# A change to a kernel

A Trainium2 kernel in raw Bass. Each change is traced through the code before it is run; then its result is given, and at the end why.

## The inputs

From the reference program:

~~~python
D_MODEL = 1024
BATCH = 1
SEQ = 128
DEPTH = 2
DEC_BATCH = 1
DEC_SEQ = 512
PAST_LEN = 128
GRID_W = 64
N_EVEN = (DEPTH + 1) // 2
N_ODD = DEPTH // 2
NORM_EPS = 1e-6
GDN_HEADS = 4
GDN_DK = 128
GDN_DV = 128
GDN_CONV_W = 5
GDN_CHUNK = 64
HY_CH = 512
HY_ORDER = 2
HY_CONV_W = 3
HY_EMB = 33
HY_BANDS = (HY_EMB - 1) // 2
HY_FILTER_HIDDEN = 64
HY_DECAY_TARGET = 1e-2
HY_SHORT_DECAY_PCT = 0.3
HY_LONG_DECAY_PCT = 1.5
GQA_HEADS = 4
GQA_KV_HEADS = 2
GQA_HEAD_DIM = 128
MLA_HEADS = 4
MLA_Q_RANK = 256
MLA_KV_RANK = 128
MLA_NOPE_DIM = 128
MLA_ROPE_DIM = 64
MLA_V_DIM = 128
ROPE_THETA = 10000.0
Q_BLOCK = 128
GDN_QK_W = GDN_HEADS * GDN_DK
GDN_W = GDN_HEADS * GDN_DV
EVEN_SPLITS = (GDN_QK_W, GDN_QK_W, GDN_W, 2 * GDN_HEADS, 2 * GDN_HEADS, GDN_W, HY_CH, HY_CH, HY_CH, HY_CH)
EVEN_IN = sum(EVEN_SPLITS)
EVEN_MIX = GDN_W + HY_CH
GQA_W = GQA_HEADS * GQA_HEAD_DIM
GQA_KV_W = GQA_KV_HEADS * GQA_HEAD_DIM
MLA_W = MLA_HEADS * MLA_V_DIM
ODD_IN = sum(ODD_SPLITS)
~~~

The reference program's inputs, by name, type and shape:

~~~text
x_prompt: float32 [1, 128, 1024]
x_sample: float32 [1, 512, 1024]
state_gdn_fwd: float32 [1, 1, 4, 128, 128]
state_gdn_bwd: float32 [1, 1, 4, 128, 128]
cache_gqa_k: float32 [1, 1, 128, 2, 128]
cache_gqa_v: float32 [1, 1, 128, 2, 128]
cache_mla_ckv: float32 [1, 1, 128, 128]
cache_mla_kpe: float32 [1, 1, 128, 64]
c: float32 [1, 1024]
c_ctx: float32 [1024]
mod_w: float32 [2, 1024, 3072]
mod_b: float32 [2, 3072]
pre_norm_g: float32 [2, 1024]
post_norm_g: float32 [2, 1024]
even_in_w: float32 [1, 1024, 4112]
gdn_conv_w: float32 [1, 5, 1536]
gdn_a_log: float32 [1, 2, 4]
gdn_dt_bias: float32 [1, 2, 4]
gdn_norm_g: float32 [1, 128]
hyena_conv_w: float32 [1, 3, 1536]
hyena_conv_b: float32 [1, 1536]
hyena_ffn_w1: float32 [1, 33, 64]
hyena_ffn_b1: float32 [1, 64]
hyena_ffn_w2: float32 [1, 64, 64]
hyena_ffn_b2: float32 [1, 64]
hyena_ffn_w3: float32 [1, 64, 2048]
hyena_sin_freq: float32 [1, 2, 64]
hyena_bias: float32 [1, 2, 512]
even_out_w: float32 [1, 1024, 1024]
odd_in_w: float32 [1, 1024, 2496]
gqa_q_norm_g: float32 [1, 128]
gqa_k_norm_g: float32 [1, 128]
mla_q_norm_g: float32 [1, 256]
mla_q_up: float32 [1, 256, 768]
mla_kv_norm_g: float32 [1, 128]
mla_kv_up: float32 [1, 128, 1024]
odd_out_w: float32 [1, 1024, 1024]
~~~

## The kernel

This version passes the check below. Parts that the changes do not touch are left out, as marked.

~~~python
import math
from contextlib import ExitStack
import numpy as np
import concourse.bass as bass
from concourse import mybir
F32 = mybir.dt.float32
I32 = mybir.dt.int32
ALU = mybir.AluOpType
ACT = mybir.ActivationFunctionType
AXX = mybir.AxisListType.X
P = 128
D = 1024
KD = D // P
LS, LP = 512, 128
NT = (LS + LP) // P
TS = LS // P
TP = TS
TOK = LS + LP
H = 4
CH = 512
EPS = 1e-6
BANKS = 8
Q0, K0, V0, AB0, ZG0, HV0, HX10, HX20, HG0 = 0, 512, 1024, 1536, 1552, 2064, 2576, 3088, 3600
GQ0, GK0, GG0, MQ0, MG0 = 0, 512, 1024, 1536, 1984
RQ, RKV, ROPE = 256, 128, 64
WC = 256
WSLOTS = 3
# ... lines 28 to 34 left out
EARLY = [(0, j) for j in range(8)]
LATE = [(1, j) for j in range(8)] + [(0, j) for j in range(8, 12)]
LAST = [(1, j) for j in range(8, 12)]
def row(which):
    return ("row%d.%d" % which, 1)
def col(which):
    return ("col%d.%d" % which, 1)
# ... lines 42 to 44 left out
FILLS = [("film", 2), ("vectors", 2), ("film2", 2), ("filt0", 2 * NT), row((0, 0)), ("filt1", 2 * NT),
# ... lines 46 to 51 left out
    + [("tr_hx", NT), ("fft0", 10), ("hx21", 3), ("hg0", 3), ("fft0_back", 5), ("fft1", 10), ("hg1", 3),
       ("in_q0", 3), ("fft1_back", 5)] + with_two("in_q1", 10) + [
# ... lines 54 to 56 left out
         ("inv0", CHAINS[0]), ("inv0_0", 3 * CHAINS[0]), ("keys2", 2), ("inv0_1", 3 * CHAINS[0]), ("keys3", 2),
         ("inv0_2", 2 * CHAINS[0]), ("keys4", 2), ("in_z0", 3),
         ("inv1", CHAINS[1]), ("inv1_0", 3 * CHAINS[1]), ("inv1_1", 3 * CHAINS[1]), ("inv1_2", 2 * CHAINS[1]),
# ... lines 60 to 68 stand in the diff
         ("sample", 4), ("sample", 5), ("sample", 6), ("sample", 7), ("prompt", 4)]
def fill_starts(fills):
    start, at = {}, 0
# ... lines 72 to 102 left out
NORM_ORDER = [TP, 1, 2, 0, 3]
def constants():
# ... lines 105 to 119 left out
    half = np.arange(P) + 0.5
# ... lines 121 to 132 left out
        tt = np.linspace(0.0, 1.0, n, dtype=f32)[:, None]
# ... lines 134 to 141 left out
    for width in (128, ROPE):
        r = width // 2
        half = r // 2
# ... lines 145 to 153 left out
def program(nc, a, out, consts):
    start = fill_starts(FILLS)
    ctx = ExitStack()
    with ctx:
        def sb(name, shape, dt=F32):
            return ctx.enter_context(nc.sbuf_tensor(name, shape, dt))
        def sem(name):
            return ctx.enter_context(nc.semaphore(name))
        ps = ctx.enter_context(nc.psum_tensor("ps", [P, BANKS, 512], F32))
        ctx.enter_context(nc.allow_non_contiguous_dma("small parameter vectors"))
        hT = sb("hT", [P, KD, TOK])
        mix = sb("mix", [P, 8, TOK])
        wring = sb("wring", [P, WSLOTS, KD, WC])
# ... lines 167 to 186 left out
        ostat = ab[:, :, :].rearrange("p t c -> p (t c)").rearrange("p (a t c) -> p a t c", a=2, t=NT)
        eps = sb("eps", [P, 3])
        phase = sb("phase", [P, 28704])
        def view(at, *shape):
            n = int(np.prod(shape))
            v = phase[:, at:at + n]
            if len(shape) == 1:
                return v
            names = "abcd"[:len(shape)]
            return v.rearrange(f"p ({' '.join(names)}) -> p {' '.join(names)}",
                               **{k: s for k, s in zip(names, shape)})
# ... lines 198 to 207 left out
        pflat = pad[:, :, :].rearrange("p s n -> p (s n)")
# ... lines 209 to 254 left out
        rr, vn, S, Sp = dec[0], dec[1], gm0[0], gm0[1]
        diag0 = hflat[:, 0:2048].rearrange("p (n c) -> p n c", c=P)
        y_l = [view(7680, NT, D), view(0, NT, D)]
        gb_l = [view(12800, 2, D), view(17152, 2, D)]
        diag1 = view(5120, 8, P)
        xn = view(23040, NT, D)
        ztm, v_all = view(0, NT, 5, WC), view(6400, NT + 1, WC)
        rope, g_rows = view(7936, TS, 384), view(9472, 3, P)
        q_up, kv_up = view(9856, 2, 768), view(11392, 1024)
        c_k, c_ckv, c_kpe = view(12416, 2 * P), view(12672, P), view(12800, ROPE)
        oq, ok = view(13056, H, TOK), view(15616, 2, TOK + P)
        mqT, ckvT = view(17152, 2, TOK), view(18432, TOK + P)
# ... lines 267 to 278 stand in the diff
        rows_in = sem("rows_in")
        film_in = sem("film_in")
        film2_in = sem("film2_in")
# ... lines 282 to 293 left out
        odd_in = sem("odd_in")
# ... lines 295 to 336 left out
        diag_ready = sem("diag_ready")
        ysq_ready = sem("ysq_ready")
# ... lines 339 to 345 stand in the diff
        cache_out = sem("cache_out")
        wide_zero = sem("wide_zero")
# ... lines 348 to 354 left out
        row_f = {which: start[row(which)[0]] for which in EARLY + LATE + LAST}
        col_f = {which: start[col(which)[0]] for which in EARLY + LATE + LAST}
        turned_f = [start["hT0"] + n for n in range(2 * NT)], \
            [start["hT1.%d" % (n // 2)] + n % 2 for n in range(2 * NT)]
# ... lines 359 to 366 stand in the diff
        def bank(f):
            return ps[:, f % BANKS, :]
        def wait_full(eng, f):
            eng.wait_ge(bank_full[f % BANKS], f // BANKS + 1)
        def wait_free(eng, f):
            if f >= BANKS:
                eng.wait_ge(bank_free[f % BANKS], f // BANKS)
        def wait_drained(eng, f):
            eng.wait_ge(bank_free[f % BANKS], f // BANKS + 1)
        def full(f):
            return bank_full[f % BANKS]
# ... lines 378 to 386 stand in the diff
            return slice(t * P, t * P + P) if t < TS else slice(CMP, CMP + P)
        def halves(ap, b):
            return ap.rearrange("p (h n two b) -> p h n two b", h=H, two=2, b=b)
        def chunk_list():
            lst = []
            mod = a["mod_w"]
            even, odd = a["even_in_w"][0], a["odd_in_w"][0]
            def modulation_chunk(which):
                return (mod[which[0]], WC * which[1], WC, row_f[which])
            lst += [modulation_chunk(which) for which in EARLY]
            late = [modulation_chunk(which) for which in LATE]
            columns = [c0 + WC * half for c0 in (HV0, HX10, HX20) for half in range(2)]
            for n, f in enumerate(hy_rows):
                lst.append((even, columns[n], WC, f + 2))
                if n < 5:
                    lst += [late.pop(0), late.pop(0)]
            for half, f in enumerate(hy_gates):
                lst.append((even, HG0 + WC * half, WC, f + 2))
            for j, f in enumerate(qkv_f):
                lst.append((even, (Q0, K0, V0)[j // 2] + WC * (j % 2), WC, f + 2))
                if j == 1:
                    lst += late
            lst.append((even, ZG0 + WC, WC, start["in_z1"] + 2))
# ... lines 410 to 421 stand in the diff
        chunks = chunk_list()
        chunk_of = {}
        for i, ch in enumerate(chunks):
            chunk_of[ch[3]] = i
        z1_at = chunk_of[start["in_z1"] + 2]
        slot_of = [i % WSLOTS for i in range(len(EARLY))]
        evens = 0
        for _, _, _, last in chunks[len(EARLY):z1_at - 4]:
            if last in row_f.values():
                slot_of.append(1)
            else:
                slot_of.append((2, 0)[evens % 2])
# ... lines 434 to 440 stand in the diff
            w3_in = a["hyena_ffn_w3"][0].rearrange("k (o s c) -> k o s c", o=2, s=2)
            for half in range(2):
                for sign in range(2):
                    sp.dma_start(w3[64 * half:64 * half + 64, :, sign, :], w3_in[:, :, half, :]).then_inc(tap_in, 16)
            r1 = rows[:, 0:128]
            sp.dma_start(r1[80:88, :], a["c"].rearrange("l (r c) -> (l r) c", c=P)).then_inc(cond_in, 16)
            sp.dma_start(r1[88:96, :], a["c_ctx"].rearrange("(r c) -> r c", c=P)).then_inc(cond_in, 16)
            def load_chunk(i):
# ... lines 449 to 454 stand in the diff
                sp.dma_start(wchunk(i)[:, :, 0:n], w[:, c0:c0 + n].rearrange("(k p) n -> p k n", p=P))\
                  .then_inc(w_landed[slot_of[i]], 16)
            sp.dma_start(window[:, 0:TS, :], consts["k_window"].rearrange("(t p) n -> p t n", p=P)).then_inc(window_in, 16)
            sp.dma_start(window[:, TP, :], consts["k_window_p"]).then_inc(window_in, 16)
            sp.dma_start(skip_rows[0:1, :], a["hyena_bias"].rearrange("l o c -> l (o c)")).then_inc(window_in, 16)
            load_chunk(0)
            sp.dma_start(dft, consts["k_dft"].rearrange("(t p) n -> p t n", p=P)).then_inc(dft_in, 16)
            sp.dma_start(dneg, consts["k_dneg"]).then_inc(dft_in, 16)
            sp.dma_start(dft_p, consts["k_dft_p"]).then_inc(dft_in, 16)
            load_chunk(1)
            load_chunk(2)
            sp.dma_start(x[:, 0:TS, :], a["x_sample"][0].rearrange("(t p) d -> p t d", p=P)).then_inc(x_in, 16)
            sp.dma_start(x[:, TP, :], a["x_prompt"][0]).then_inc(x_in, 16)
            for i in range(3, len(chunks)):
                load_chunk(i)
            for t in range(NT):
                sp.wait_ge(x_ready, NT + t + 1)
                dst = out["y_sample"][0, toks(t), :] if t < TS else out["y_prompt"][0]
                sp.dma_start(dst, x[:, t, :]).then_inc(y_stored, 16)
            sp.wait_ge(y_stored, 16 * NT)
        @block.gpsimd
        def _(pool):
            steps = [0]
            def chained(ins):
                steps[0] += 1
                ins.then_inc(pool_step, 1)
                pool.wait_ge(pool_step, steps[0])
            nc.gpsimd.memset(one[:, :], 1.0).then_inc(const_ok, 1)
            nc.gpsimd.memset(eps[:, 0:1], EPS).then_inc(const_ok, 1)
            nc.gpsimd.memset(eps[:, 1:2], EPS * P).then_inc(const_ok, 1)
# ... lines 485 to 550 left out
            def root_heads(n):
                pool.wait_ge(oss_ready, n + 1)
                st = slice(4 * NORM_ORDER[n], 4 * NORM_ORDER[n] + 4)
# ... lines 554 to 579 left out
            pool.dma_start(x[:, 0:TS, :], a["x_sample"][0].rearrange("(t p) d -> p t d", p=P)).then_inc(xback_in, 16)
            pool.dma_start(x[:, TP, :], a["x_prompt"][0]).then_inc(xback_in, 16)
# ... lines 582 to 589 left out
            pool.dma_start(v_all[:, NT, :], a["cache_gqa_v"][0, 0].rearrange("t h d -> t (h d)")).then_inc(odd_in, 16)
            pool.dma_start(rope, consts["k_rope"].rearrange("(t p) n -> p t n", p=P)).then_inc(odd_in, 16)
            for n, nm in enumerate(("gqa_q_norm_g", "gqa_k_norm_g", "mla_kv_norm_g")):
                pool.dma_start(g_rows[:, n, :], a[nm].broadcast_to([P, P])).then_inc(odd_in, 16)
            pool.dma_start(q_up, a["mla_q_up"][0].rearrange("(k p) n -> p k n", p=P)).then_inc(odd_in, 16)
            pool.dma_start(kv_up, a["mla_kv_up"][0]).then_inc(odd_in, 16)
# ... lines 596 to 602 stand in the diff
            pool.wait_ge(wide_zero, 2)
            pool.wait_ge(onorm_ready, NT)
            wait_drained(pool, in_f[5][NT - 1])
            pool.dma_start(out["new_gqa_k"][0, 0].rearrange("t h d -> t (h d)"), ztm[:, TP, 2, :]).then_inc(stored, 16)
            pool.dma_start(out["new_gqa_v"][0, 0].rearrange("t h d -> t (h d)"), v_all[:, TP, :]).then_inc(stored, 16)
            pool.dma_start(out["new_mla_ckv"][0, 0], ztm[:, TP, 4, 0:RKV]).then_inc(stored, 16)
            pool.dma_start(out["new_mla_kpe"][0, 0], ztm[:, TP, 4, RKV:RKV + ROPE]).then_inc(stored, 16)
# ... lines 610 to 612 left out
            wait_full(pool, start["tr_att"] + 3 * NT - 1)
# ... lines 614 to 623 left out
        def _(act):
            steps = [0]
            def chained(ins):
                steps[0] += 1
                ins.then_inc(act_step, 1)
                act.wait_ge(act_step, steps[0])
# ... lines 630 to 643 left out
            act.dma_start(pos_rows[0:33, LS:TOK], consts["k_pos_p"]).then_inc(film_in, 16)
# ... lines 645 to 655 left out
            def take_film(layer):
                act.wait_ge(col_ready, layer + 1)
                for n, (c0, c1) in enumerate(((0, LS), (LS, TOK))):
# ... lines 659 to 662 left out
                    nc.scalar.activation(h2[:, c0:c1], bank(f)[:, 0:c1 - c0], ACT.Identity,
                                         scale=film_w[:, 258 + layer:259 + layer],
                                         bias=film_w[:, 262 + layer:263 + layer]).then_inc(film_ready, 1)
# ... lines 666 to 668 left out
            def take_modulation_rows(which):
                for group in (EARLY, LATE):
                    if which in group[2:]:
                        wait_full(act, col_f[group[group.index(which) - 2]])
                f = row_f[which]
                wait_full(act, f)
                nc.scalar.activation(rows_at[which], bank(f)[:, 0:WC], ACT.Copy).then_inc(free(f), 1)
# ... lines 676 to 720 left out
            def modulate_x(layer, places):
                for n in places:
                    t = NORM_ORDER[n] if layer == 1 else n
                    f = turned_f[layer][2 * n]
                    wait_full(act, f)
                    if n == 0:
                        act.wait_ge(acol_ready, layer + 1)
                    for k in range(4):
                        c = 0 if t < TS else 1
                        ins = nc.scalar.activation(hT[:, k, toks(t)], bank(f)[:, k * P:k * P + P],
                                                   ACT.Identity, bias=modc_l[layer][:, k, c:c + 1],
                                                   scale=acol_l[layer][:, k, c:c + 1])
                    ins.then_inc(free(f), 1)
            modulate_x(0, range(NT))
            def take_gates(f, m0):
                for m in range(2):
                    wait_full(act, f + m)
                    nc.scalar.activation(mix[:, m0 + m, 0:LS], bank(f + m), ACT.Silu).then_inc(free(f + m), 1)
                wait_full(act, f + 2)
                nc.scalar.activation(mix[:, m0:m0 + 2, LS:TOK],
                                     bank(f + 2)[:, 0:2 * P].rearrange("p (m n) -> p m n", m=2), ACT.Silu)\
                    .then_inc(free(f + 2), 1)
# ... lines 743 to 835 left out
            for n, g in enumerate(inv_groups):
# ... lines 837 to 846 left out
                for l in range(len(LEVELS) - 1):
                    for m, (t, d) in enumerate(chains):
                        f = g["levels"][l] + 2 * nch + m
                        wait_full(act, f)
                        nc.scalar.activation(Uinv[:, 2 * t + d, :], bank(f), ACT.Copy).then_inc(free(f), 1)
# ... lines 852 to 880 left out
            def take_output(layer, j, t, f):
                y = y_l[layer]
                wait_full(act, f)
                nc.scalar.activation(y[:, t, WC * j:WC * j + WC], bank(f)[:, 0:WC], ACT.Copy).then_inc(free(f), 1)
# ... lines 885 to 891 left out
            for n, t in enumerate(NORM_ORDER):
                for j in range(4):
                    take_output(0, j, t, out_f[0][4 * n + j])
                    if n >= 1 and j == 1:
                        square_x(1, NORM_ORDER[n - 1])
                if n >= 1:
                    act.wait_ge(sq_ready, NT + n)
                square_output(0, n, t, out_f[0][4 * n + 3])
                if n in (2, 3):
# ... lines 901 to 931 stand in the diff
                    f += 1
                    wait_full(act, f)
                    nc.scalar.activation(ok[:, :, toks(t)], bank(f)[:, 0:2 * P].rearrange("p (h c) -> p h c", h=2),
                                         ACT.Copy)
                    for k in range(2):
                        ins = nc.scalar.activation(mqT[:, k, toks(t)], bank(f)[:, (2 + k) * P:(3 + k) * P], ACT.Copy,
                                                   scale=vec1[:, 97 + k:98 + k])
# ... lines 939 to 942 left out
                    nc.scalar.activation(kpT[0:ROPE, toks(t)], bank(f)[0:ROPE, P:2 * P], ACT.Copy).then_inc(free(f), 1)
# ... lines 944 to 950 left out
            for n, dst in ((0, qnT),):
                for h in range(H):
                    f = start["q_nope"] + h
                    wait_full(act, f)
                    nc.scalar.activation(dst[:, h, 0:LS], bank(f), ACT.Copy).then_inc(free(f), 1)
# ... lines 956 to 959 left out
            for t in range(NT):
                f = start["q_pe"] + t
                wait_full(act, f)
                nc.scalar.activation(qpe[:, t, :], bank(f)[:, 0:WC], ACT.Copy).then_inc(free(f), 1)
            for h in range(H):
                f = start["k_nope"] + h
                wait_full(act, f)
                nc.scalar.activation(knT[:, h, 0:LS], bank(f), ACT.Copy).then_inc(free(f), 1)
            for g in range(2):
                f = start["k_nope"] + H + g
                wait_full(act, f)
                nc.scalar.activation(knT[:, 2 * g:2 * g + 2, LS:TOK + P],
                                     bank(f).rearrange("p (h c) -> p h c", h=2), ACT.Copy).then_inc(free(f), 1)
            for t in range(NT + 1):
                f = start["v_up"] + t
                wait_full(act, f)
                nc.scalar.activation(vm[:, t, :], bank(f), ACT.Copy).then_inc(free(f), 1)
# ... lines 977 to 981 left out
            def exponentials(u):
                kind, h = UNITS[u]
                scale = (P if h < 4 else P + ROPE) ** -0.5
# ... lines 985 to 989 left out
                for g in range(4):
                    act.wait_ge(max_ready, 4 * u + g + 1)
                    keys = slice(LS, 640) if kind == "sample" else slice(0, P)
                    if kind == "sample":
                        nc.scalar.activation(prob[u % 2][:, g, 0:LS], bank(f + 1 + g), ACT.Exp, scale=scale,
                                             bias=nmax[:, u % 2, g:g + 1], accum_out=ssum[:, u % 2, 0, g:g + 1])\
                            .then_inc(free(f + 1 + g), 1)
                    ins = nc.scalar.activation(prob[u % 2][:, g, keys], bank(f)[:, g * P:g * P + P], ACT.Exp,
                                               scale=scale, bias=nmax[:, u % 2, g:g + 1],
                                               accum_out=ssum[:, u % 2, 1, g:g + 1])
# ... lines 1000 to 1021 left out
        def _(pe):
            def mm(o, l, r, first=True, last=True):
                return nc.tensor.matmul(o, l, r, start=first, stop=last)
# ... lines 1025 to 1037 left out
            def gather_modulation(which):
                f = row_f[which]
                wait_free(pe, f)
                pe.wait_ge(scond_ready, 2)
                i = chunk_of[f]
                wait_chunk(pe, i)
                for k in range(KD):
                    q = 32 * (k % 4)
                    ins = nc.tensor.matmul(bank(f)[q:q + 32, 0:WC], scond[:, k, :], wchunk(i)[:, k, :],
                                           start=k < 4, stop=k >= 4, tile_position=(0, q))
                ins.then_inc(full(f), 1)
            def turn_modulation(which):
                f = col_f[which]
                wait_free(pe, f)
                wait_drained(pe, row_f[which])
                for m in range(2):
                    ins = nc.tensor.transpose(bank(f)[:, m * P:m * P + P], rows_at[which][:, m * P:m * P + P], idn)
                ins.then_inc(full(f), 1)
# ... lines 1056 to 1134 left out
            def project_cm(f, pair=()):
                i = chunk_of[f + 2]
                wait_chunk(pe, i)
                w = wchunk(i)
                for m in range(2):
                    wait_free(pe, f + m)
                    for k in range(KD):
                        ins = mm(bank(f + m), w[:, k, m * P:m * P + P], hT[:, k, 0:LS], k == 0, k == KD - 1)
                    ins.then_inc(full(f + m), 1)
                    if waiting:
                        turn_modulation(waiting.pop())
                    if m == 0 and pair:
                        gather_modulation(pair[0])
                        waiting.append(pair[0])
                if f == hy_rows[0]:
                    for n in range(2):
                        wait_drained(pe, turned_f[0][2 * TP + n])
                wait_free(pe, f + 2)
                for m in range(2):
                    for k in range(KD):
                        ins = mm(bank(f + 2)[:, m * P:m * P + P], w[:, k, m * P:m * P + P], hT[:, k, LS:TOK],
                                 k == 0, k == KD - 1)
                ins.then_inc(full(f + 2), 1)
                if pair:
                    gather_modulation(pair[1])
                    waiting.append(pair[1])
# ... lines 1161 to 1420 left out
            def turn_xn(n):
                pe.wait_ge(xn_ready, NT + n + 1)
                t = NORM_ORDER[n]
                for g in range(2):
                    turn4(turned_f[1][2 * n + g], lambda k: xn[:, t, (4 * g + k) * P:(4 * g + k + 1) * P])
            def project_tm(j, n):
                w = WC if j < 5 else RKV + ROPE
                f, t = in_f[j][n], NORM_ORDER[n]
                i = chunk_of[in_f[j][NT - 1]]
                wait_chunk(pe, i)
                if j == 0:
                    for g in range(2):
                        wait_drained(pe, turned_f[1][2 * n + g])
                wait_free(pe, f)
                for k in range(KD):
                    ins = mm(bank(f)[:, 0:w], hT[:, k, toks(t)], wchunk(i)[:, k, 0:w], k == 0, k == KD - 1)
                ins.then_inc(full(f), 1)
            pe.wait_ge(hy_done, 5)
            for n, t in enumerate(NORM_ORDER):
                wait_drained(pe, tr_o_f[n])
                for j in range(4):
                    project_out(j, t, out_f[0][4 * n + j])
                if n == 0:
                    for i in range(1, NT):
# ... lines 1445 to 1462 stand in the diff
                    pe.wait_ge(onorm_ready, t + 1)
                    turn4(f, lambda h: ztm[:, t, h // 2, (h % 2) * P:(h % 2) * P + P])
                    turn4(f + 1, lambda h: ztm[:, t, 2 + h // 2, (h % 2) * P:(h % 2) * P + P])
                    wait_free(pe, f + 2)
                    nc.tensor.transpose(bank(f + 2)[:, 0:P], ztm[:, t, 4, 0:P], idn)
                    nc.tensor.transpose(bank(f + 2)[0:ROPE, P:2 * P], ztm[:, t, 4, P:P + ROPE], idn)\
                        .then_inc(full(f + 2), 1)
                else:
                    pe.wait_ge(odd_in, 160)
# ... lines 1472 to 1475 left out
                    nc.tensor.transpose(bank(f)[0:ROPE, 3 * P:4 * P], c_kpe, idn).then_inc(full(f), 1)
            wait_drained(pe, start["tr_att"] + 3 * NT)
# ... lines 1478 to 1583 left out
        def _(dve):
            steps = [0]
            def chained(ins):
                steps[0] += 1
                ins.then_inc(dve_step, 1)
                dve.wait_ge(dve_step, steps[0])
            tt, ts, stt = nc.vector.tensor_tensor, nc.vector.tensor_scalar, nc.vector.scalar_tensor_tensor
# ... lines 1591 to 1597 left out
            hi = float(np.float32(np.round(two_pi * 1024) / 1024))
            lo = two_pi - hi
            dve.wait_ge(film_col, 16 * 4)
            ts(film_w[:, 260:262], film_w[:, 258:260], 1.0 / two_pi, None, ALU.mult)
            for layer in range(2):
# ... lines 1603 to 1607 left out
                pieces = [(start[("film", "film2")[layer]] + n, c0, c1) for n, (c0, c1) in enumerate(((0, LS), (LS, TOK)))]
                for n in (1, 0):
                    f, c0, c1 = pieces[n]
# ... lines 1611 to 1627 left out
            def take_modulation(which):
                layer, j = which
                f = col_f[which]
                to = modc_l[layer][:, 2 * j:2 * j + 2, :]
                wait_full(dve, f)
                nc.vector.tensor_reduce(to, bank(f)[:, 0:2 * P].rearrange("p (m q c) -> p m c q", m=2, q=4)[:, :, 0:2, :],
                                        AXX, ALU.add).then_inc(free(f), 1)
                wait_drained(dve, f)
                tt(to, to, vec1[:, 24 * layer + 2 * j:24 * layer + 2 * j + 2].unsqueeze(2).broadcast_to([P, 2, 2]),
                   ALU.add).then_inc(mod_ready, 1)
                modulated.append(which)
                dve.wait_ge(mod_ready, len(modulated))
# ... lines 1640 to 1658 left out
            def gate_factors(layer):
                tt(gcol_l[layer][:, :, :], modc_l[layer][:, 16:24, :],
                   vec1[:, 64 + 8 * layer:72 + 8 * layer].unsqueeze(2).broadcast_to([P, KD, 2]),
                   ALU.mult).then_inc(acol_ready, 1)
# ... lines 1663 to 1696 left out
            def modulate_x(layer, places):
                for n in places:
                    t = NORM_ORDER[n] if layer == 1 else n
                    f = turned_f[layer][2 * n + 1]
                    wait_full(dve, f)
                    for k in range(4, KD):
                        c = 0 if t < TS else 1
                        ins = ts(hT[:, k, toks(t)], bank(f)[:, (k - 4) * P:(k - 4) * P + P],
                                 acol_l[layer][:, k, c:c + 1], modc_l[layer][:, k, c:c + 1], ALU.mult, ALU.add)
                    ins.then_inc(free(f), 1)
# ... lines 1707 to 1830 left out
            def sum_heads(n):
                for t in range(NT):
                    i = NT * n + t
                    dve.wait_ge(sq2_ready, i + 1)
                    dst = stat[:, 0, 4 * t:4 * t + 4] if n == 0 else gsm[:, T3, t, 0:4]
# ... lines 1836 to 1946 left out
            def sum_squares(n):
                dve.wait_ge(osq_ready, n + 1)
                st = slice(4 * NORM_ORDER[n], 4 * NORM_ORDER[n] + 4)
# ... lines 1950 to 2026 left out
            for n, t in enumerate(NORM_ORDER):
                if n == NT - 1:
                    modulate_x(1, (2, 3))
                post_norm(0, n, t)
                if n in (2, 3):
# ... lines 2032 to 2046 stand in the diff
                def split(ap, heads_):
                    return ap.rearrange("p (h a two b) -> p h a two b", h=heads_, a=2, two=2, b=b)
                def table(ap, i):
                    return ap.rearrange("p (a two b) -> p a two b", a=2, two=2, b=b)[:, :, i, :]\
                        .unsqueeze(1).broadcast_to([P, n, 2, b])
                for i in range(2):
                    ins = tt(split(scratch, n)[:, :, :, i, :], split(v, n)[:, :, :, 1 - i, :], table(sin, i), ALU.mult)
                chained(ins)
# ... lines 2055 to 2076 stand in the diff
                nc.vector.tensor_copy(oq[:, :, toks(t)], heads(bank(f))).then_inc(free(f), 1)
            for t in range(TS):
                wait_drained(dve, start["q_pe"] + t)
                rotate(qpe[:, t, :], 4, ROPE, rope[:, t, 2 * P:2 * P + ROPE],
                       rope[:, t, 2 * P + ROPE:2 * P + 2 * ROPE]).then_inc(qpe_ready, 1)
                dve.wait_ge(qpe_ready, t + 1)
            def maxima(u):
                kind, h = UNITS[u]
                scale = (P if h < 4 else P + ROPE) ** -0.5
# ... lines 2086 to 2094 left out
                else:
                    wait_full(dve, f)
                    chained(nc.vector.tensor_reduce(smax[:, u % 2, 0, :], heads(bank(f)), AXX, ALU.max))
                    ts(nmax[:, u % 2, :], smax[:, u % 2, 0, :], -scale, None, ALU.mult).then_inc(max_ready, 4)
# ... lines 2099 to 2111 left out
            def gate_output(u):
# ... lines 2113 to 2115 left out
                if kind == "sample":
                    tt(mix[:, h, 0:LS], bank(f), mix[:, h, 0:LS], ALU.mult).then_inc(free(f), 1)
                else:
                    tt(mix[:, h:h + 4, LS:TOK], heads(bank(f)), mix[:, h:h + 4, LS:TOK], ALU.mult).then_inc(free(f), 1)
# ... lines 2120 to 2142 left out
    arrays, ins, outs, tables = {}, {}, {}, {}
# ... lines 2144 to 2146 left out
        ins[name] = nc.dram_tensor(f"in_{name}", v.shape, mybir.dt.from_np(v.dtype), kind="ExternalInput").ap()
# ... lines 2148 to 2155 left out
~~~

## The check

Each version is built for the chip and then run in the instruction-level simulator with its race detector on. The run must end, and the outputs must be finite and agree with the reference within bounds. A version can fail by a data race, a semaphore race, a deadlock, NaN or inf, wrong values, a read of memory that it has not written, or a refusal by the build. The simulator fills memory that was never written with NaN and refuses most reads of bytes that still belong to an earlier tile.

## Change 1, to the kernel above

~~~diff
--- before.py
+++ after.py
@@ -60,9 +60,9 @@
          ("scan", 10 * NT - 6),
          ("tr_o0", 1), ("gate0", 4), ("out0.0", 4), ("tr_o", NT - 1), ("out0.1", 4), ("out0.2", 4), ("hT1.0", 2),
          ("out0.3", 4), ("hT1.1", 2), ("out0.4", 4), ("hT1.2", 2), ("hT1.3", 2), ("in_tm0", 4), ("hT1.4", 2),
-         ("in_tm0.4", 1), row(LAST[0]), ("in_tm1", NT), col(LAST[0]), row(LAST[1]), ("in_tm2", NT),
-         col(LAST[1]), row(LAST[2]), ("in_tm3", NT), col(LAST[2]), row(LAST[3]), ("in_tm4", NT), col(LAST[3]),
-         ("in_tm5", NT), ("in_g", 12), ("tr_att", 3 * NT + 1),
+         ("in_tm0.4", 1), row(LAST[0]), row(LAST[1]), ("st0", 8), col(LAST[0]), col(LAST[1]), row(LAST[2]),
+         ("st1", 8), col(LAST[2]), row(LAST[3]), ("in_tm5", NT), col(LAST[3]),
+         ("st2", 8), ("st3", 8), ("st4", 8), ("st5", 8), ("tr_att", 3 * NT + 1),
          ("q_nope", 5), ("q_pe", NT), ("k_nope", 6), ("v_up", NT + 1), ("tr_qpe", NT),
          ("att", 8 * 11 + 2 * 3 + 4), ("out1", 4 * NT)]
 UNITS = [("sample", 0), ("sample", 1), ("sample", 2), ("sample", 3), ("prompt", 0),
@@ -267,12 +267,16 @@
         qnT, qpT = view(19200, H, TOK), view(21760, H, TOK)
         qpe, knT = view(24320, NT, WC), view(25600, H, TOK + P)
         vm, kpT = hflat[:, 0:3072].rearrange("p (t n) -> p t n", t=NT + 1), hflat[:, 3072:3072 + TOK + P]
+        mixed = [view(23040 + 1024 * n, 4, 2 * P) for n in range(4)]
+        wsum = [view(12864 + 1024 * n, 4, WC) for n in range(4)]
+        wsum_half = [[view(12864 + 2048 * s + 512 * n, 4, P) for n in range(4)] for s in range(2)]
+        first, second, third = [view(27136 + 512 * n, 512) for n in range(3)]
         prob = [view(0, H, 640), view(2560, H, 640)]
         probT = [view(7936, NT, 512), view(10496, NT, 512)]
         GE, BE, CS, EG, NEG, TOT, KDF, GL, T0, T1, T3 = range(11)
         bank_full = [sem(f"bank_full{b}") for b in range(BANKS)]
         bank_free = [sem(f"bank_free{b}") for b in range(BANKS)]
-        w_landed = [sem(f"w_landed{s}") for s in range(WSLOTS + 1)]
+        w_landed = [sem(f"w_landed{s}") for s in range(WSLOTS + 3)]
         dve_step = sem("dve_step")
         act_step = sem("act_step")
         pool_step = sem("pool_step")
@@ -339,7 +343,9 @@
         yrstd_ready = sem("yrstd_ready")
         x_ready = sem("x_ready")
         z_ready = sem("z_ready")
-        osum_ready = sem("osum_ready")
+        mixed_ready = sem("mixed_ready")
+        wsum_ready = sem("wsum_ready")
+        middle_ready = sem("middle_ready")
         oinv_ready = sem("oinv_ready")
         onorm_ready = sem("onorm_ready")
         qpe_ready = sem("qpe_ready")
@@ -359,8 +365,9 @@
         tr_o_f = [start["tr_o0"]] + [start["tr_o"] + n for n in range(NT - 1)]
         out_f = [[start["out0.%d" % n] + j for n in range(NT) for j in range(4)],
                  [start["out1"] + NT * j + t for j in range(4) for t in range(NT)]]
-        in_f = [[start["in_tm0.4"] if (j, n) == (0, NT - 1) else start["in_tm%d" % j] + n for n in range(NT)]
-                for j in range(6)]
+        in_f = {j: [start["in_tm0.4"] if (j, n) == (0, NT - 1) else start["in_tm%d" % j] + n for n in range(NT)]
+                for j in (0, 5)}
+        st_f = [[start["st%d" % s] + n for n in range(8)] for s in range(6)]
         inv_groups, sum_f, key_f = inverse_fills(start)
         units = unit_fills(start["att"])
         last_U = [g["levels"][-1] + 2 * len(g["chains"]) - 1 for g in inv_groups]
@@ -378,9 +385,19 @@
         def free(f):
             return bank_free[f % BANKS]
         def wchunk(i):
-            return wring[:, slot_of[i], :, :] if slot_of[i] < WSLOTS else view(0, KD, WC)
+            return wring[:, slot_of[i], :, :] if slot_of[i] < WSLOTS else view((0, 16960, 19008)[slot_of[i] - WSLOTS], KD, WC)
         def wait_chunk(eng, i):
             eng.wait_ge(w_landed[slot_of[i]], 16 * (slot_of[:i].count(slot_of[i]) + 1))
+        PAIRS = ((1, 2), (3, 4))
+        def token_rows(j):
+            return v_all[:, 0:NT, :] if j == 3 else ztm[:, :, j - (j > 3), :]
+        def chunk_halves(s):
+            if s < 2:
+                wa, wb = wchunk(chunk_of[st_f[s][6]]), wchunk(chunk_of[st_f[s][7]])
+            else:
+                w = wchunk(chunk_of[st_f[s][7]])
+                wa, wb = w[:, :, 0:P], w[:, :, P:2 * P]
+            return wa[:, 0:4, :], wb[:, 0:4, :], wa[:, 4:8, :], wb[:, 4:8, :]
         def toks(t):
             return slice(t * P, t * P + P)
         def cols(t):
@@ -410,12 +427,13 @@
             lst.append((even, ZG0, WC, start["in_z0"] + 2))
             for j in range(4):
                 lst.append((a["even_out_w"][0], WC * j, WC, out_f[0][4 * (NT - 1) + j]))
-            for n, c0 in enumerate((GQ0, GQ0 + WC, GK0, GK0 + WC, MQ0, MQ0 + WC)):
-                lst.append((odd, c0, WC if n < 5 else RKV + ROPE, in_f[n][NT - 1]))
-                if n < len(LAST):
-                    lst.append(modulation_chunk(LAST[n]))
+            lst.append((odd, GQ0, WC, in_f[0][NT - 1]))
+            lst += [(odd, GQ0 + WC, WC, st_f[0][6]), (odd, GK0, WC, st_f[0][7])]
+            lst += [modulation_chunk(LAST[0]), modulation_chunk(LAST[1])]
+            lst += [(odd, GK0 + WC, WC, st_f[1][6]), modulation_chunk(LAST[2]), (odd, MQ0, WC, st_f[1][7])]
+            lst += [(odd, MQ0 + WC, RKV + ROPE, in_f[5][NT - 1]), modulation_chunk(LAST[3])]
             for j, c0 in enumerate((GG0, GG0 + WC, MG0, MG0 + WC)):
-                lst.append((odd, c0, WC, start["in_g"] + 3 * j + 2))
+                lst.append((odd, c0, WC, st_f[2 + j][7]))
             for j in range(4):
                 lst.append((a["odd_out_w"][0], WC * j, WC, start["out1"] + NT * j + NT - 1))
             return lst
@@ -434,7 +452,7 @@
                 evens += 1
         slot_of += [2, 1, 0, 1, WSLOTS - 1, WSLOTS - 1]
         slot_of += range(WSLOTS + 1)
-        slot_of += [i % WSLOTS for i in range(len(chunks) - len(slot_of))]
+        slot_of += [4, 5, 0, 1, 2, 4, 1, 2, 5, 0, 4, 1, 2, 0, 1, 2, 0, 1]
         block = ctx.enter_context(nc.Block())
         @block.sync
         def _(sp):
@@ -449,6 +467,8 @@
                 w, c0, n, last = chunks[i]
                 if last == out_f[0][4 * (NT - 1)]:
                     wait_full(sp, last_U[-1])
+                if last == in_f[0][NT - 1]:
+                    wait_full(sp, tr_o_f[0])
                 earlier = [n_ for n_ in range(i) if slot_of[n_] == slot_of[i]]
                 if earlier:
                     wait_full(sp, chunks[earlier[-1]][3])
@@ -596,7 +616,7 @@
             pool.dma_start(c_k, a["cache_gqa_k"][0, 0].rearrange("t h d -> t (h d)")).then_inc(odd_in, 16)
             pool.dma_start(c_ckv, a["cache_mla_ckv"][0, 0]).then_inc(odd_in, 16)
             pool.dma_start(c_kpe, a["cache_mla_kpe"][0, 0]).then_inc(odd_in, 16)
-            wait_full(pool, start["in_g"] + 11)
+            wait_full(pool, st_f[5][7])
             nc.gpsimd.memset(kpT[ROPE:P, :], 0.0).then_inc(wide_zero, 1)
             pool.wait_ge(wide_zero, 1)
             nc.gpsimd.memset(qpT[ROPE:P, :, :], 0.0).then_inc(wide_zero, 1)
@@ -901,31 +921,82 @@
                     modulate_x(1, (n - 2,))
             modulate_x(1, (2, 3))
             square_x(1, NORM_ORDER[NT - 1])
-            for j in range(6):
-                for n, t in enumerate(NORM_ORDER):
-                    f = in_f[j][n]
-                    w = WC if j < 5 else RKV + ROPE
-                    dst = v_all[:, t, :] if j == 3 else ztm[:, t, j - (j > 3), 0:w]
-                    wait_full(act, f)
-                    nc.scalar.activation(dst, bank(f)[:, 0:w], ACT.Copy).then_inc(free(f), 1)
-                    if j == 0 and n == 3:
-                        modulate_x(1, (4,))
-                if j < len(LAST):
-                    take_modulation_rows(LAST[j])
+            def take_tm(j, n):
+                t, w = NORM_ORDER[n], WC if j < 5 else RKV + ROPE
+                f = in_f[j][n]
+                wait_full(act, f)
+                nc.scalar.activation(ztm[:, t, j - (j > 3), 0:w], bank(f)[:, 0:w], ACT.Copy).then_inc(free(f), 1)
+            def copy_first(s):
+                f, w = st_f[s][0], 512 if s < 2 else WC
+                wait_full(act, f)
+                if s:
+                    wait_drained(act, st_f[s - 1][6])
+                nc.scalar.activation(first[:, 0:w], bank(f)[:, 0:w], ACT.Copy).then_inc(free(f), 1)
+            def take_pair(s):
+                f = st_f[s][4]
+                wait_full(act, f)
+                for n, j in enumerate(PAIRS[s]):
+                    ins = nc.scalar.activation(token_rows(j)[:, TP, :], bank(f)[:, n * WC:n * WC + WC], ACT.Copy)
+                ins.then_inc(free(f), 1)
+            def take_gate_pair(s):
+                m0 = 2 * (s - 2)
+                f = st_f[s][4]
+                wait_full(act, f)
+                nc.scalar.activation(mix[:, m0:m0 + 2, LS:TOK],
+                                     bank(f)[:, 0:2 * P].rearrange("p (m n) -> p m n", m=2), ACT.Silu)\
+                    .then_inc(free(f), 1)
+                for f in st_f[s][5:8]:
+                    wait_drained(act, f)
+                nc.scalar.activation(mix[:, m0:m0 + 2, 0:LS], mix[:, m0:m0 + 2, 0:LS], ACT.Silu)
+            squared = []
+            def square_columns(t, ns):
+                z = ztm[:, t, :, :].rearrange("p j c -> p (j c)")
+                if squared:
+                    act.wait_ge(z_ready, len(squared))
+                for n in ns:
+                    lo, w = ((n * P, P) if n < 6 else (8 * P, P) if n == 6 else (6 * P, 2 * P))
+                    nc.scalar.activation(pflat[:, lo:lo + w], z[:, lo:lo + w], ACT.Square,
+                                         accum_out=ostat[:, 0, t, n:n + 1]).then_inc(z_ready, 1)
+                    squared.append(n)
+            def inverse_norms(pieces):
+                act.wait_ge(z_ready, len(squared))
+                for lo, hi, n in pieces:
+                    ins = nc.scalar.activation(ostat[:, 1, :, lo:hi], ostat[:, 0, :, lo:hi], ACT.Ln, scale=1.0 / n,
+                                               bias=eps[:, 0:1])
+                chained(ins)
+                lo, hi = pieces[0][0], pieces[-1][1]
+                nc.scalar.activation(ostat[:, 1, :, lo:hi], ostat[:, 1, :, lo:hi], ACT.Exp, scale=-0.5)\
+                    .then_inc(oinv_ready, 1)
+            for n in range(NT):
+                take_tm(0, n)
+                if n == 3:
+                    modulate_x(1, (4,))
+            take_modulation_rows(LAST[0])
+            take_modulation_rows(LAST[1])
+            copy_first(0)
+            take_pair(0)
+            take_modulation_rows(LAST[2])
+            for f in st_f[0][4:8]:
+                wait_drained(act, f)
+            for t in range(2):
+                square_columns(t, range(6))
+            copy_first(1)
+            for t in range(2, NT):
+                square_columns(t, range(6))
+            inverse_norms([(0, 6, P)])
+            take_pair(1)
+            take_modulation_rows(LAST[3])
+            for n in range(NT):
+                take_tm(5, n)
+            for f in st_f[1][4:8]:
+                wait_drained(act, f)
             wait_drained(act, in_f[5][NT - 1])
             for t in range(NT):
-                z = ztm[:, t, :, :].rearrange("p j c -> p (j c)")
-                for n in range(8):
-                    lo, w = ((n * P, P) if n < 6 else (8 * P, P) if n == 6 else (6 * P, 2 * P))
-                    if n == 0 and t >= 1:
-                        act.wait_ge(z_ready, 8 * t)
-                    nc.scalar.activation(pflat[:, lo:lo + w], z[:, lo:lo + w], ACT.Square,
-                                         accum_out=ostat[:, 0, t, n:n + 1]).then_inc(z_ready, 1)
-            act.wait_ge(osum_ready, 1)
-            chained(nc.scalar.activation(ostat[:, 1, :, :], ostat[:, 0, :, :], ACT.Ln))
-            nc.scalar.activation(ostat[:, 1, :, :], ostat[:, 1, :, :], ACT.Exp, scale=-0.5).then_inc(oinv_ready, 1)
-            for j in range(4):
-                take_gates(start["in_g"] + 3 * j, 2 * j)
+                square_columns(t, (6, 7))
+            inverse_norms([(6, 7, P), (7, 8, RQ)])
+            for s in range(2, 6):
+                copy_first(s)
+                take_gate_pair(s)
             for t in range(NT + 1):
                 f = start["tr_att"] + 3 * t
                 if t < NT:
@@ -1445,18 +1516,64 @@
                         turn_heads(i)
                 for i in {2: (0,), 3: (1,), 4: (2, 3)}.get(n, ()):
                     turn_xn(i)
-            for j in range(6):
-                if 1 < j < 6 and j - 2 < len(LAST):
-                    turn_modulation(LAST[j - 2])
-                for n in range(NT):
-                    if (j, n) == (0, NT - 1):
-                        turn_xn(n)
-                    project_tm(j, n)
-                if j < len(LAST):
-                    gather_modulation(LAST[j])
-            for j in range(4):
-                f = start["in_g"] + 3 * j
-                project_cm(f)
+            A11, A12, A21, A22 = [hT[:, 4 * k:4 * k + 4, WC * r:WC * r + WC] for r in range(2) for k in range(2)]
+            def half_product(s, f, rows_, w):
+                wait_free(pe, f)
+                for i in range(2 if s < 2 else 1):
+                    for k in range(4):
+                        if s < 2:
+                            ins = mm(bank(f)[:, i * WC:i * WC + WC], rows_[:, k, i * P:i * P + P], w[:, k, :],
+                                     k == 0, k == 3)
+                        else:
+                            ins = mm(bank(f)[:, 0:WC], w[:, k, :], rows_[:, k, :], k == 0, k == 3)
+                ins.then_inc(full(f), 1)
+            def seven_products(s):
+                X, W, V, Z, R, V2, X2, Z2 = st_f[s]
+                B11, B12, B21, B22 = chunk_halves(s)
+                T1, T2, T3, T4 = wsum if s < 2 else wsum_half[s % 2]
+                S1, S2, S3, S4 = mixed
+                for f in ((X2, Z2) if s < 2 else (Z2,)):
+                    wait_chunk(pe, chunk_of[f])
+                half_product(s, X, A11, B11)
+                pe.wait_ge(mixed_ready, 4)
+                pe.wait_ge(wsum_ready, 4 * s + 4)
+                half_product(s, W, S2, T2)
+                half_product(s, V, S3, T3)
+                half_product(s, Z, S1, T1)
+                wait_free(pe, R)
+                if s < 2:
+                    for n, f in enumerate((X2, Z2)):
+                        w = wchunk(chunk_of[f])
+                        for k in range(KD):
+                            ins = mm(bank(R)[:, n * WC:n * WC + WC], hT[:, k, LS:TOK], w[:, k, :], k == 0, k == KD - 1)
+                else:
+                    w = wchunk(chunk_of[Z2])
+                    for m in range(2):
+                        for k in range(KD):
+                            ins = mm(bank(R)[:, m * P:m * P + P], w[:, k, m * P:m * P + P], hT[:, k, LS:TOK],
+                                     k == 0, k == KD - 1)
+                ins.then_inc(full(R), 1)
+                half_product(s, V2, A22, T4)
+                half_product(s, X2, A12, B21)
+                half_product(s, Z2, S4, B22)
+            for n in range(NT):
+                if n == NT - 1:
+                    turn_xn(n)
+                project_tm(0, n)
+            gather_modulation(LAST[0])
+            gather_modulation(LAST[1])
+            seven_products(0)
+            turn_modulation(LAST[0])
+            turn_modulation(LAST[1])
+            gather_modulation(LAST[2])
+            seven_products(1)
+            turn_modulation(LAST[2])
+            gather_modulation(LAST[3])
+            for n in range(NT):
+                project_tm(5, n)
+            turn_modulation(LAST[3])
+            for s in range(2, 6):
+                seven_products(s)
             for t in range(NT + 1):
                 f = start["tr_att"] + 3 * t
                 if t < NT:
@@ -2032,15 +2149,57 @@
                     modulate_x(1, (n - 2,))
                 dve.wait_ge(rstd_ready, NT + n + 1)
                 ts(xn[:, t, :], x[:, t, :], stat[:, 1, t:t + 1], None, ALU.mult).then_inc(xn_ready, 1)
-            modulate_x(1, (NT - 1,))
-            for which in LAST:
-                take_modulation(which)
-            gate_factors(1)
-            dve.wait_ge(z_ready, 8 * NT)
-            ts(ostat[:, 0, :, 0:7], ostat[:, 0, :, 0:7], 1.0 / P, EPS, ALU.mult, ALU.add)
-            ts(ostat[:, 0, :, 7:8], ostat[:, 0, :, 7:8], 1.0 / RQ, EPS, ALU.mult, ALU.add).then_inc(osum_ready, 1)
-            dve.wait_ge(oinv_ready, 1)
-            dve.wait_ge(odd_in, 160)
+            def sum_chunks(s):
+                B11, B12, B21, B22 = chunk_halves(s)
+                T1, T2, T3, T4 = wsum if s < 2 else wsum_half[s % 2]
+                before = {1: 0, 2: 1, 3: 1}.get(s, s - 2 if s > 3 else None)
+                if before is not None:
+                    wait_full(dve, st_f[before][5])
+                for f in (st_f[s][6:8] if s < 2 else st_f[s][7:8]):
+                    wait_chunk(dve, chunk_of[f])
+                tt(T3, B22, B12, ALU.subtract).then_inc(wsum_ready, 1)
+                tt(T1, B12, B11, ALU.subtract).then_inc(wsum_ready, 1)
+                dve.wait_ge(wsum_ready, 4 * s + 2)
+                tt(T2, B22, T1, ALU.subtract).then_inc(wsum_ready, 1)
+                dve.wait_ge(wsum_ready, 4 * s + 3)
+                tt(T4, B21, T2, ALU.subtract).then_inc(wsum_ready, 1)
+            def sum_rows():
+                A11, A12, A21, A22 = [hT[:, 4 * k:4 * k + 4, WC * r:WC * r + WC] for r in range(2) for k in range(2)]
+                S1, S2, S3, S4 = mixed
+                for n in range(NT):
+                    for g in range(2):
+                        wait_drained(dve, turned_f[1][2 * n + g])
+                tt(S1, A21, A22, ALU.add).then_inc(mixed_ready, 1)
+                tt(S3, A11, A21, ALU.subtract).then_inc(mixed_ready, 1)
+                dve.wait_ge(mixed_ready, 1)
+                tt(S2, S1, A11, ALU.subtract).then_inc(mixed_ready, 1)
+                dve.wait_ge(mixed_ready, 3)
+                tt(S4, A12, S2, ALU.subtract).then_inc(mixed_ready, 1)
+            def result_block(s, r, half):
+                if s < 2:
+                    return token_rows(PAIRS[s][half])[:, 2 * r:2 * r + 2, :]
+                return mix[:, 2 * (s - 2) + half, WC * r:WC * r + WC]
+            def block_of(s, v):
+                return v.rearrange("p (i c) -> p i c", i=2) if s < 2 else v[:, 0:WC]
+            def add_products(s, f, dst, other, more=True):
+                wait_full(dve, f)
+                ins = tt(dst, block_of(s, bank(f)), block_of(s, other), ALU.add)
+                ins.then_inc(free(f) if more else middle_ready, 1)
+            def add_middle(s):
+                X, W, V, Z, R, V2, X2, Z2 = st_f[s]
+                wait_drained(dve, X)
+                add_products(s, W, block_of(s, second), first)
+                wait_drained(dve, W)
+                add_products(s, V, block_of(s, third), second)
+                wait_drained(dve, V)
+                add_products(s, Z, result_block(s, 1, 1), third, False)
+                add_products(s, Z, block_of(s, second), second)
+            def add_last(s):
+                X, W, V, Z, R, V2, X2, Z2 = st_f[s]
+                add_products(s, V2, result_block(s, 1, 0), third)
+                add_products(s, X2, result_block(s, 0, 0), first)
+                wait_drained(dve, Z)
+                add_products(s, Z2, result_block(s, 0, 1), second)
             def rotate(v, n, width, cos, sin):
                 b = width // 4
                 scratch = pflat[:, 0:n * width]
@@ -2055,22 +2214,67 @@
                 vh = v.rearrange("p (h c) -> p h c", h=n)
                 chained(tt(vh, vh, cos.unsqueeze(1).broadcast_to([P, n, width]), ALU.mult))
                 return tt(v, v, scratch, ALU.add)
-            for t in range(NT):
+            def scale_columns(t, pieces):
                 z = ztm[:, t, :, :].rearrange("p j c -> p (j c)")
-                for lo, n, w, i, g in ((0, 4, P, 0, 0), (4 * P, 2, P, 4, 1), (8 * P, 1, P, 6, 2), (6 * P, 1, 2 * P, 7, None)):
+                for lo, n, w, i, g in pieces:
                     v = z[:, lo:lo + n * w].rearrange("p (h c) -> p h c", h=n)
                     ins = tt(v, v, ostat[:, 1, t, i:i + n].unsqueeze(2).broadcast_to([P, n, w]), ALU.mult)
                     if g is not None:
                         chained(ins)
                         chained(tt(v, v, g_rows[:, g, :].unsqueeze(1).broadcast_to([P, n, w]), ALU.mult))
+                return ins
+            def norm_grouped(t):
+                z = ztm[:, t, :, :].rearrange("p j c -> p (j c)")
+                scale_columns(t, ((0, 4, P, 0, 0), (4 * P, 2, P, 4, 1)))
+                if t < TS:
+                    chained(rotate(z[:, 0:4 * P], 4, P, rope[:, t, 0:P], rope[:, t, P:2 * P]))
+                    chained(rotate(z[:, 4 * P:6 * P], 2, P, rope[:, t, 0:P], rope[:, t, P:2 * P]))
+            def norm_latent(t):
+                z = ztm[:, t, :, :].rearrange("p j c -> p (j c)")
+                ins = scale_columns(t, ((8 * P, 1, P, 6, 2), (6 * P, 1, 2 * P, 7, None)))
                 if t < TS:
                     chained(ins)
-                    chained(rotate(z[:, 0:4 * P], 4, P, rope[:, t, 0:P], rope[:, t, P:2 * P]))
-                    chained(rotate(z[:, 4 * P:6 * P], 2, P, rope[:, t, 0:P], rope[:, t, P:2 * P]))
                     ins = rotate(z[:, 9 * P:9 * P + ROPE], 1, ROPE, rope[:, t, 2 * P:2 * P + ROPE],
                                  rope[:, t, 2 * P + ROPE:2 * P + 2 * ROPE])
                 ins.then_inc(onorm_ready, 1)
                 dve.wait_ge(onorm_ready, t + 1)
+            sum_chunks(0)
+            modulate_x(1, (NT - 1,))
+            sum_rows()
+            add_middle(0)
+            add_last(0)
+            take_modulation(LAST[0])
+            take_modulation(LAST[1])
+            sum_chunks(1)
+            add_middle(1)
+            add_last(1)
+            take_modulation(LAST[2])
+            sum_chunks(2)
+            dve.wait_ge(odd_in, 160)
+            dve.wait_ge(oinv_ready, 1)
+            norm_grouped(0)
+            sum_chunks(3)
+            norm_grouped(1)
+            take_modulation(LAST[3])
+            gate_factors(1)
+            add_middle(2)
+            add_last(2)
+            norm_grouped(2)
+            sum_chunks(4)
+            add_middle(3)
+            add_last(3)
+            norm_grouped(3)
+            sum_chunks(5)
+            add_middle(4)
+            add_last(4)
+            norm_grouped(4)
+            dve.wait_ge(oinv_ready, 2)
+            norm_latent(0)
+            add_middle(5)
+            for t in range(1, 4):
+                norm_latent(t)
+            add_last(5)
+            norm_latent(4)
             for t in range(NT):
                 f = start["tr_att"] + 3 * t
                 wait_full(dve, f)
~~~

### Trace

1. Hunks in order.
- FILLS: `in_tm1`..`in_tm4` and `in_g` become `st0`..`st5`, eight fills each; the LAST rows and columns move.
- Views: `mixed` 23040..27136, `wsum` 12864..16960, `first/second/third` 27136..28672; `w_landed` grows to 6.
- Semaphores: `osum_ready` leaves; `mixed_ready`, `wsum_ready`, `middle_ready` arrive.
- `in_f` is a dict for 0 and 5; `st_f` is new. `wchunk` gains slots 4 and 5 at 16960 and 19008.
- The chunk list and slot tail change, and SP gets a wait on `tr_o_f[0]`. Pool waits on `st_f[5][7]`.
- ACT, PE and DVE get seven-product stages and interleaved norms.

2. Algebra. S1=A21+A22, S2=S1-A11, S3=A11-A21, S4=A12-S2; T1=B12-B11, T2=B22-T1, T3=B22-B12, and `tt(T4, B21, T2, ALU.subtract)` is B21-T2. X=A11B11, W=S2T2, V=S3T3, Z=S1T1. `second`=X+W, `third`=second+V, C22=third+Z, then second+=Z. C21=third+A22(B21-T2), C11=X+A12B21, C12=second+S4B22. With T4 negated, adding is the right sign. These are Winograd's identities.

3. Do indices match? `hT[:, 4k:4k+4, 256r:...]`, r outer, gives A11, A12, A21, A22. `chunk_halves` returns wa low, wb low, wa high, wb high, which is B11, B12, B21, B22. For s<2 the bank is two token tiles of 256 columns, and `result_block` writes tiles 2r..2r+1 of column block `half`. PAIRS[1]=(3,4) is columns 768 (values, `v_all`) and 1024 (`ztm` index 3). For s>=2 the output is channels by 256 tokens into `mix[:, 2(s-2)+half, 256r:]`. `first[:, 0:w]` with w=256 covers what `v[:, 0:WC]` reads.

4. Slots. After the four output chunks, the list holds 1+2+2+3+2+4+4=18 chunks, and the new tail has 18 numbers. They map as GQ0→4, st0[6]→5, st0[7]→0, LAST0→1, LAST1→2, st1[6]→4, LAST2→1, st1[7]→2, in5→5, LAST3→0, st2→4, st3→1, st4→2, st5→0, outputs 1,2,0,1. Can SP overwrite a chunk that DVE still reads? The reload of slot 5 waits for X2 of st0. PE issued X2 after `pe.wait_ge(wsum_ready, 4 * s + 4)`, so all four DVE sums are complete. The last PE use of wa is X2 (B21), of wb Z2 (B22), matching the recorded `last` fills.

5. PE order against FILLS: in_tm0.4, row0, row1, st0, col0, col1, row2, st1, col2, row3, tm5 (5), col3, st2... PE issues exactly this. From st0 start = 8q+b, col0 reuses X's bank (ACT frees it), col1 W's, row2 V's, st1 X takes Z's, st1 V2 takes col0's. Between st1 and st2 stand 1+1+5+1=8 fills, so st2 reuses col2, row3, tm5, col3.

6. Is Z's bank freed once? `add_products(..., third, False)` increments `middle_ready`, and only the second read increments `free(Z)`. One increment per fill holds. `middle_ready` has no waiter and needs none.

7. DVE read-after-write. The Trainium skill's VectorE page says DRAIN does not make a same-engine read safe. `second` after W: `wait_drained(dve, W)`. `third` after V: `wait_drained(dve, V)`. The updated `second`: `wait_drained(dve, Z)` before Z2. `sum_chunks`: T3 gives 4s+1, T1 4s+2, waited; T2 4s+3, waited; T4 4s+4. `sum_rows`: S1=1, S3=2, S2=3, with waits at 1 and 3, and PE waits 4. All closed.

8. `first` is written by ACT, read by DVE in W and X2. DVE waits X drained; ACT for s+1 waits `st_f[s-1][6]`, in its own numbering the previous X2. Closed both ways.

9. Overlap with `xn` (23040..28160): `sum_rows` waits drained on all ten `turned_f[1]` fills, so the transposes are over. `copy_first(0)` follows X full, after the same transposes in PE order. `wsum` reuse: stage 1 waits V2 of stage 0; stages 2 and 3 wait V2 of stage 1, the last T4 use; stage 4 waits stage 2's V2, stage 5 stage 3's. Closed.

10. `pflat` is shared by ACT squares and DVE `rotate`. Now they overlap in time: after `oinv_ready` 1, DVE uses 0..512 while ACT squares columns 6 and 7 into 1024..1152 and 768..1024. Squares 0..5 (0..768) precede `oinv_ready` 1. Disjoint, and `ztm` and `ostat` columns split the same way.

11. Norm inputs. Squares 0..5 need j=0,1,2: ACT took j=0 itself and waits st0[4:8]. C22 carries no free, but precedes V2's addition on the strict FIFO DVE queue. Squares 6,7 wait st1[4:8] and tm5. Ln with scale 1/P or 1/RQ and bias `eps[:, 0:1]`=EPS equals the removed DVE scaling; `chained` guards Exp. The first `oinv_ready` lets grouped heads run, and `oinv_ready` 2 guards the latent ones.

12. Deadlock walk. DVE `sum_chunks(0)` needs slots 5 and 0. Slot 0 waits out0.4's j=0 fill, already consumed by the last `post_norm`. `sum_chunks(2)` needs slot 4, waiting st1 X2, whose bank col1 DVE has freed. DVE waits `oinv_ready` 1, and ACT gets there on stage 0 results plus row LAST2 and `copy_first(1)`; PE's st1 X needs its two chunks and Z's bank. `sum_chunks(3)` needs row LAST2. col3 uses st1 Z2's bank, freed by `add_last(1)`. `sum_chunks(5)` waits st3 V2, whose `wsum_ready` 16 was given earlier. At the end PE blocks in `tr_att` on st5 V2's bank, but DVE's `add_last(5)` needs only fills already issued. No cycle.

13. Gates. ACT waits on st_f[s][5:8], then Silu in place without an increment. Later ACT work with increments precedes the attention fills DVE waits for in `gate_output`. Pool's memset of `qpT` (21760..24320) overlaps `mixed`, and waits for st5 Z2, the last S4 read. The `new_gqa_v` prompt row is written before tm5 on ACT, under `wait_drained(in_f[5][4])`.

14. LAST rows: two are taken before turning, as old PE order also had (row1 gathered before col0). row2 is gathered only after both turns. The buffers in `rows_at` are in omitted lines, but reuse is no earlier than before.

15. Slots 4 and 5 land at 16960..21056 after `wait_full(sp, tr_o_f[0])`. What lived there in the delta phase is in omitted lines. Printed views near it (`gb_l[0]` to 14848, `y_l[0]` to 12800, `xn` from 23040) are clear; `gb_l[1]`, `mqT`, `ckvT`, `qnT` come later. Likewise 14848..16960 for `wsum`.

16. Forecast: no fault in the printed lines. The riskiest new access is the early DMA into 16960..21056, guarded by `wait_full(sp, tr_o_f[0])`; if its old readers outlive that fill, a data race follows. The shared chunks are closed by `pe.wait_ge(wsum_ready, 4 * s + 4)`. A pass is the likelier outcome.

Verdict before the run: it passes the check (chance of passing: 77 in 100).

### Result

The version passed the check.

## Why change 1 passed

A near version failed with a data race:

~~~text
RaceCondition: Single-core race (core 0)
READ(phase) without proper synchronization with prior op WRITE(phase) which is Activation instruction #397, but this READ is only synchronized with Activation instructions through #392.
Prior Instruction I-1236 : ACT Activation wait:S[bank_full6]>=55 out=[dt.float32@phase_set+1024:[[28704, 128], [1, 192]]] in=[dt.float32@ps_set+3072:[[4096, 128], [1, 192]], 0, 1, 0] func=ActivationFunctionType.Copy  update:S[bank_free6]++1
[cut]
~~~

From that version to this one:

~~~diff
--- before.py
+++ after.py
@@ -977,5 +977,5 @@
             take_pair(0)
             take_modulation_rows(LAST[2])
-            for f in st_f[0][5:8]:
+            for f in st_f[0][4:8]:
                 wait_drained(act, f)
             for t in range(2):
@@ -989,6 +989,7 @@
             for n in range(NT):
                 take_tm(5, n)
-            for f in st_f[1][5:8]:
+            for f in st_f[1][4:8]:
                 wait_drained(act, f)
+            wait_drained(act, in_f[5][NT - 1])
             for t in range(NT):
                 square_columns(t, (6, 7))
~~~

The easiest place to break is ACT reading its own fresh copies. `take_tm(5, n)` writes 192 columns of `ztm`, and `square_columns(t, (6, 7))` on the same engine reads the first 128 of them next.

The message gives the write as phase+1024, `[1, 192]`, from ps+3072. Offset 1024 is `ztm` tile 0, index 4, and 3072 is bank 6. `bank_full6>=55` makes it fill 8·54+6=438. Tile 0 is n=3 in `NORM_ORDER`, so the last `tm5` fill is 439, in bank 7. The reader is not named; it is likely the n=6 square of tile 0, which starts at column 8·128=1024.

The near version waited only for `st_f[1][5:8]`, all earlier fills, so instruction #397 was not covered. `wait_drained(act, in_f[5][NT - 1])` waits for the completion increment of the last copy on ACT's strict FIFO queue, and so covers all five.

The rule comes from the message together with the repair, since the printed part of the message names the writer alone: an engine's own earlier write must be synchronized before the read. The Trainium skill's VectorE page supports it, reporting a ScalarE accumulator output read stale as the next op's `scale`. The message does not name the pair behind the widening to `st_f[0][4:8]` or `st_f[1][4:8]`; what either one alone would cause is not run.

On a chip. No chip run of this version is shown, and a pass in the simulator leaves that open.

The trace in hindsight. Step 11 decided it: "Squares 6,7 wait st1[4:8] and tm5" names the wait that the near version lacked. It is thin, since it never says that ACT's own copies need the wait; for j=0 it only says "ACT took j=0 itself".

Step 3 is false where it gives `PAIRS[1]` as columns 768 "and 1024 (`ztm` index 3)". The second chunk of `PAIRS[1]` is `MQ0`, weight column 1536; 1024 is `GG0`. The conclusion survives.

Step 16 ranks the early DMA as riskiest, not this read. Step 15 rests on left-out lines and covers `wsum` only from 14848, leaving out its overlap with `gb_l[0]` at 12864..14848. Step 14 rests on the left-out `rows_at`. The passing run settles these doubts for the simulator only.

To carry over. When a serial stage is split and interleaved, check for each engine that reads its own recent output that a completion wait covers the last such write, not only the other engines' results.
